# A change to a kernel

A Trainium2 kernel in raw Bass. Each change is traced through the code before it is run; then its result is given, and at the end why.

## The inputs

From the reference program:

~~~python
D_MODEL = 1024
BATCH = 1
SEQ = 256
DEPTH = 2
N_MIXERS = 2
N_POOL_LAYERS = (DEPTH + 1) // 2
N_ATTN_LAYERS = DEPTH // 2
POOL_WINDOWS = (2, 4, 8, 16)
POOL_GROUPS = len(POOL_WINDOWS)
POOL_CH = D_MODEL // POOL_GROUPS
ATTN_PATTERNS = ((128, 1), (512, 4), (2048, 16))
N_ATTN_GROUPS = len(ATTN_PATTERNS)
HEAD_DIM = 64
N_HEADS = D_MODEL // HEAD_DIM
Q_BLOCK = 128
N_EXPERTS = 64
TOP_K = 8
N_EXPERT_GROUPS = 8
TOPK_GROUPS = 4
D_EXPERT = 256
D_SHARED = 256
ROUTED_SCALE = 2.5
EXPERT_ROWS = 256
ALPHA = (2 * DEPTH) ** 0.25
BETA = (8 * DEPTH) ** -0.25
LN_EPS = 1e-5
kernel_name = "hybrid_pool_dilated_attn_moe_deepnorm"
F32 = jnp.float32
_drawn_inputs = setup_inputs
def setup_inputs(seed: int = 0) -> dict:
    key = jax.random.key(seed)
    ks = jax.random.split(key, 22)
    D = D_MODEL
    def nrm(k, shape, std):
        return jax.random.normal(k, shape, F32) * std
    return {
        "x": nrm(ks[0], (BATCH, SEQ, D), 1.0),
        "c": nrm(ks[1], (BATCH, D), 1.0),
        "ada_w": nrm(ks[2], (DEPTH, D, 6 * D), 0.2 * D ** -0.5),
        "ada_b": nrm(ks[3], (DEPTH, 6 * D), 0.02),
        "pool_w_in": nrm(ks[4], (N_POOL_LAYERS, D, D), D ** -0.5),
        "pool_w_grp": nrm(ks[5], (N_POOL_LAYERS, POOL_GROUPS, POOL_CH, POOL_CH), POOL_CH ** -0.5),
        "pool_scale": 1.0 + nrm(ks[6], (N_POOL_LAYERS, D), 0.1),
        "pool_w_out": nrm(ks[7], (N_POOL_LAYERS, D, D), BETA * D ** -0.5),
        "attn_w_in": nrm(ks[8], (N_ATTN_LAYERS, D, N_ATTN_GROUPS * 3 * D), D ** -0.5),
        "attn_w_out": nrm(ks[9], (N_ATTN_LAYERS, D, D), BETA * D ** -0.5),
        "ln1_g": 1.0 + nrm(ks[10], (DEPTH, D), 0.05),
        "ln1_b": nrm(ks[11], (DEPTH, D), 0.02),
        "router_w": nrm(ks[12], (DEPTH, D, N_EXPERTS), D ** -0.5),
        "router_b": nrm(ks[13], (DEPTH, N_EXPERTS), 0.01),
        "exp_w_gu": nrm(ks[14], (DEPTH, N_EXPERTS, D, 2 * D_EXPERT), D ** -0.5),
        "exp_w_down": nrm(ks[15], (DEPTH, N_EXPERTS, D_EXPERT, D), BETA * D_EXPERT ** -0.5),
        "sh_w_gu": nrm(ks[16], (DEPTH, D, 2 * D_SHARED), D ** -0.5),
        "sh_w_down": nrm(ks[17], (DEPTH, D_SHARED, D), BETA * D_SHARED ** -0.5),
        "ln2_g": 1.0 + nrm(ks[18], (DEPTH, D), 0.05),
        "ln2_b": nrm(ks[19], (DEPTH, D), 0.02),
    }
def setup_inputs(seed=0):
    import zlib
    import numpy as np
    out = dict(_drawn_inputs(seed))
    spreads = {}
    factors = {}
    for name, (base, spread) in spreads.items():
        noise = np.random.default_rng([zlib.crc32(name.encode()), seed]).standard_normal(out[name].shape)
        drawn = base * np.exp(spread * noise) if base else spread * noise
        out[name] = __import__('jax').numpy.asarray(drawn.astype(out[name].dtype))
    for name, factor in factors.items():
        out[name] = (out[name] * factor).astype(out[name].dtype)
    return out
~~~

## The kernel

This version passes the check below. Parts that the changes do not touch are left out, as marked.

~~~python
import math
from contextlib import ExitStack
import numpy as np
import concourse.bass as bass
from concourse import mybir
F32 = mybir.dt.float32
F32R = mybir.dt.float32r
BF16 = mybir.dt.bfloat16
I32 = mybir.dt.int32
ALU = mybir.AluOpType
ACT = mybir.ActivationFunctionType
AX = mybir.AxisListType
P = 128
D = 1024
KD = D // P
T = 256
TT = T // P
LAYERS = 2
MODS = 6
SH1, SC1, G2, G1, SH2, SC2 = range(MODS)
SOURCE = {SH1: 0, SC1: 1, G1: 2, SH2: 3, SC2: 4, G2: 5}
POOL_WINDOWS = (2, 4, 8, 16)
NG = 3
DILATIONS = (1, 4, 16)
STEPS = (128, 128, 128)
HD = 64
HEADS = 16
HB = 4
BATCHES = HEADS // HB
BCOL = HB * HD
E = 64
TOPK = 8
EG = 8
TOPG = 4
HID = 256
KH = HID // P
ROUTED_SCALE = 2.5
SLOTS = 64
QUAD = 4
NQ = E // QUAD
OCT = 2 * QUAD
NO = E // OCT
ALPHA = (2 * LAYERS) ** 0.25
EPS = 1e-5
HALF = 512
UNIT = 2048
UNITS = 12
OUTSIDE = 1e30
C_ID, C_TRI, C_SLOT, C_LOW = 0, 128, 256, 320
C_SEL, C_ONE, C_TOKEN_OF_ROW, C_TOKEN = 384, 385, 386, 388
C_WORDS = C_TOKEN + T
SLOT_COLS = 3 * 8 + 2
COL_COND, COL_POOL, COL_BIAS, COL_NORM = 0, 8, 16, 80
COL_WORDS = 128
ADA_SLICES = 2 * MODS * LAYERS
ON_PE = (10, 11, 12, 13, 14, 15)
QUARTERS = 4
QCOL = D // QUARTERS
ON_DVE = (4, 5, 6, 7, 8, 9, 16, 17, 18, 19, 20, 21, 22, 23)
# ... lines 60 to 78 left out
    for it in range(TT):
# ... lines 80 to 88 left out
def slope(g, h):
    n = NG * HEADS
    return float(np.float32(2.0) ** np.float32(-8.0 * (g * HEADS + h + 1) / n))
class Steps:
    def __init__(self, engine, sem):
        self.engine, self.sem, self.n = engine, sem, 0
    def __call__(self, instruction):
        instruction.then_inc(self.sem, 1)
        self.n += 1
        return instruction
    def settle(self):
        self.engine.wait_ge(self.sem, self.n)
def build(nc, a, out):
    ctx = ExitStack()
    with ctx:
        def sb(name, shape, dt=F32):
            return ctx.enter_context(nc.sbuf_tensor(name, shape, dt))
        def sem(name):
            return ctx.enter_context(nc.semaphore(name))
        arena = (nc.sbuf_base + 31) // 32 * 32
        W = sb("weights", [P, UNITS * UNIT])
        M = sb("phase_memory", [P, 12288])
# ... lines 111 to 155 left out
        PS = ctx.enter_context(nc.psum_tensor("psum", [P, 8, HALF], F32))
        ident = cst[:, C_ID:C_ID + P]
        trib, onesb = (cbf[:, n * P:(n + 1) * P] for n in range(2))
        BGU, BD, BG = 4, 5, 7
        def phase(name, byte, shape, dt=F32):
            return nc.alloc_sbuf_tensor_at(name, shape, dt, offset=arena + 4 * UNITS * UNIT + byte)
        def in_route(name, n, shape, dt=F32):
            return nc.alloc_sbuf_tensor_at(name, shape, dt, offset=at_route + 4 * TT * E * n)
# ... lines 164 to 169 left out
        def in_weights(name, unit, shape, dt=F32, byte=0):
            return nc.alloc_sbuf_tensor_at(name, shape, dt, offset=arena + 4 * UNIT * unit + byte)
# ... lines 172 to 182 left out
        HT = phase("hidden_T", 43008, [P, KH, P])
        PT = phase("slots_T", 44032, [P, T], F32R)
# ... lines 185 to 202 left out
        def units(u0, n):
            return W[:, u0 * UNIT:(u0 + n) * UNIT]
# ... lines 205 to 207 left out
        def ada_half(n):
            return n % 2 if ada_slice[n][1] in (G1, G2) else 1 - n % 4 // 2 if 6 <= n < 10 else n % 4 // 2
# ... lines 210 to 216 left out
        def loaded(n):
            return ada_in[ada_place[n]], 16 * ada_place[:n + 1].count(ada_place[n])
        def sum_bank(n):
            return 3 if n >= 17 else 2 if n == 16 else (6, 7, 4, 5)[n - 12] if n >= 12 else 6 + n % 2
        def bank_read(n):
            return n if n >= 16 else 0 if n < 2 else min(n - 1, 12)
        def sums(n):
            return acc[:, n % 2, :] if n >= 16 or n % 4 < 2 or n in (10, 11) else more_sums[:, n % 4 - 2, :]
        def sums_free(n):
            return max(16, n - 1) if n >= 16 else n - 1 if n in (10, 11) else max(4, n - 3)
        def stage_of(n):
            L, kind = ada_slice[n]
            return 2 * L + (kind in (SC2, SH2))
        def quarter_w(i, q):
            return units((0, 1, 4, 5)[q] + 2 * i, 1).rearrange("p (k n) -> p k n", k=KD)
        def shift_bank(q):
            return 6 if q else 5
        def quarter_sums(i, q):
            return acc[:, i, q % 2 * QCOL:(q % 2 + 1) * QCOL]
# ... lines 236 to 238 left out
        def gu_w(s, k):
            return units(6 * (s // 2) + 2 * (k // 4) + s % 2, 1)[:, k % 4 * HALF:(k % 4 + 1) * HALF]
        def dn_w(s):
            return units(6 * (s // 2) + 4 + s % 2, 1).rearrange("p (k n) -> p k n", k=KH)
        FIRST_ORDER = (0, 1, 2, 3, 4, 5, 7, 6)
        def gu_half(n, h):
            return units(6 * n + 2 * h, 2)
        def dn_pair(n):
            return units(6 * n + 4, 2)
        RAW = 4
        RAW_UNITS = (9, 8, None, 10)
        SLICES = 9 * BATCHES + 4
        def slice_w(n):
            if RAW_UNITS[n % RAW] is None:
                return raw_extra[:, :, :]
            return units(RAW_UNITS[n % RAW], 1).rearrange("p (k n) -> p k n", k=KD)
        def proj_banks(n):
            return slice(4 + 2 * (n % 2), 6 + 2 * (n % 2))
        def is_query(n):
            return n < 9 * BATCHES and n % 9 % 3 == 0
# ... lines 259 to 288 left out
        raw_in = [sem(f"slice_in{n}") for n in range(RAW)]
        w_hi, w_lo = sem("slice_high"), sem("slice_low")
        dist_in = sem("dist_in")
        proj_mm, proj_high, proj_copied = sem("proj_mm"), sem("proj_high"), sem("proj_copied")
# ... lines 293 to 319 left out
        def bc_t(v):
            return v[:, None, :].broadcast_to([P, TT, v.shape[-1]])
        FIRST = (BG, BD + 1, BD, BGU)
# ... lines 323 to 332 left out
        def scores_late(h):
            return h % HB == HB - 1 and h // HB < BATCHES - 2
        def out_of_head(h):
            return {HEADS - 5: (0, 1), HEADS - 4: (2, 3), HEADS - 3: (4, 5), HEADS - 2: (6,)}.get(h, ())
        def place(h):
            return h // HB, h % HB // 2, h % 2
        def gemv_of_head(h):
            return (18 + h // 2, h % 2) if h < 10 else (ADA_SLICES - 1, h % 2) if 12 <= h < 14 else None
        def sum_of_head(h):
            return 17 + h // 2 if h % 2 == 0 and 2 <= h <= 10 else ADA_SLICES - 1 if h == HEADS - 2 else None
        def mixer_bank(n, t):
            return ((4, 0), (0, 2), (6, 4), (0, 2))[n][t]
        def hT_bank(m, t):
            return (None, (2, 4), (0, 2), (2, 0))[m][t]
        def shared_bank(L, t):
            return 2 + t
        def hT_chunk(m, t, k):
            return PS[:, hT_bank(m, t) + k // 4, k % 4 * P:(k % 4 + 1) * P]
        def u_bank(half, t):
            return 2 + 2 * half + t
        def z_bank(g):
            return (1, 3, 0, 2)[g]
        def y1_bank(g):
            return (4, 5, 1, 3)[g]
        def tokens_in(v, ks, t):
            return v[:, ks].rearrange("p k (r i) -> p k r i", r=4)[:, :, :, t * 32:(t + 1) * 32]
        def o_in(v, h):
            hb, pair, it = place(h)
            return in_order(v, 2 * hb + pair)[:, 2 * it:2 * it + 2]
        def o_out():
            return PS[:, 2, 0:P].rearrange("p (r i) -> p r i", r=2)
        def tokens_out(t, ks):
            return tmp[:, t, ks.start * P:ks.stop * P].rearrange("p (k r i) -> p k r i", k=4, r=4)
        def in_order(v, k):
            return v[:, k].rearrange("p (i r) -> p r i", r=4)
        def gain(engine, ops, step, n, tiles=range(TT)):
            engine.wait_ge(lnp_in, 32 * (n + 1))
            if n < 3:
                engine.wait_ge(hT_mm, 4 * n + 8)
            if n in (0, 2):
                engine.wait_ge(hi_ready, TT * (n // 2 + 1))
                engine.wait_ge(lo_ready, TT * (n // 2 + 1))
            for t in tiles:
                engine.wait_ge(norm_ready, TT * n + t + 1)
                step(ops.tensor_tensor(x[:, t], x[:, t], lnp[:, 0], ALU.mult))
                step.settle()
                ops.tensor_tensor(x[:, t], x[:, t], lnp[:, 1], ALU.add).then_inc(x_ready[t], 1)
            for t in tiles:
                engine.wait_ge(x_ready[t], n + 1)
        def slice_lower(ops, n):
            ops.tensor_tensor(wr[n % 3][:, 1], slice_w(n), wr[n % 3][:, 0].bitcast(F32), ALU.subtract).then_inc(w_lo, 1)
        @block.sync
        def _(sp):
            def load_ada(n):
                L, s = ada_slice[n]
                sp.dma_start(ada_w(n)[:, :, :] if ada_place[n] in ("S", "X") else ada_w(n), a["ada_w"][L, SOURCE[s], ada_half(n)]).then_inc(loaded(n)[0], 16)
# ... lines 389 to 410 left out
            def shared(L):
                sp.dma_start(shared_gu, a["sh_w_gu"][L].rearrange("(p k) n -> p k n", k=KD)).then_inc(shw_in, 16)
                sp.dma_start(dn_w(3), a["sh_w_down"][L].rearrange("(p k) n -> p k n", k=KH)).then_inc(shw_in, 16)
# ... lines 414 to 417 left out
                def load_gu(n, h):
                    j = slice(h * 2 * UNIT, (h + 1) * 2 * UNIT)
                    sp.dma_start(gu_half(n, h), gu_all[:, n, j]).then_inc(lo.gu_in[n][h], 16)
                def load_dn(e):
                    j = slice(e % 2 * UNIT, (e % 2 + 1) * UNIT)
                    sp.dma_start(dn_pair(e // 2)[:, j], dn_all[:, e // 2, j]).then_inc(lo.dn_in[e // 2], 16)
                def load_first_pair():
                    for h in range(2):
                        load_gu(0, h)
                    sp.dma_start(dn_pair(0), dn_all[:, 0]).then_inc(lo.dn_in[0], 16)
# ... lines 428 to 459 left out
                nw = sp.value_load(waves[0:1, 0:1], min_val=1, max_val=T // SLOTS)
                with sp.If(nw > 1):
                    with sp.Fori(1, nw) as w:
                        with sp.Fori(0, NQ) as q:
                            load_quad(q * 2, w * (2 * NQ) + q * 2)
                return nw
            nw = experts(0)
            def load_slice(n):
                if n < 9 * BATCHES:
                    src = a["attn_w_in"][n % 9, n // 9]
                else:
                    src = a["attn_w_out"][n - 9 * BATCHES]
                sp.dma_start(slice_w(n), src.rearrange("p (k n) -> p k n", k=KD)).then_inc(raw_in[n % RAW], 16)
            GEMV_LOADS = (9, 13, 19, 24, 28, 33, 39)
            pairs = sp.snap(nw * (E // 2))
            before_last = sp.value_load(waves[0:1, 1:2], min_val=E // 2 - 1, max_val=T // SLOTS * (E // 2) - 1)
            halves_before = sp.value_load(waves[0:1, 2:3], min_val=E - 2, max_val=T // SLOTS * E - 2)
            halves = sp.snap(nw * E)
            sp.wait_ge(loops[0].gu_mm, before_last)
            load_ada(12)
            load_ada(13)
            sp.wait_ge(loops[0].dn_mm, halves_before)
            load_ada(14)
            sp.wait_ge(loops[0].gu_mm, pairs)
            load_slice(0)
            load_ada(15)
            load_slice(1)
            sp.wait_ge(loops[0].dn_mm, halves)
            load_slice(3)
            sp.wait_ge(y_read, 2 * TT + 1)
            load_slice(2)
            sp.dma_start(distT[:, :, :], a["dist"].rearrange("p (t n) -> p t n", t=TT)).then_inc(dist_in, 16)
            load_ada(16)
            for n in range(RAW, SLICES):
                if n in GEMV_LOADS:
                    m = 17 + GEMV_LOADS.index(n)
                    sp.wait_ge(ada_acc, m - 10)
                    load_ada(m)
                sp.wait_ge(w_lo, n - RAW + 1)
                load_slice(n)
            sp.wait_ge(w_lo, SLICES)
            sp.wait_ge(o_ready, HEADS)
            shared(1)
            sp.wait_ge(y_ready, 4 * TT)
            experts(1)
            for t in range(TT):
                sp.wait_ge(x_ready[t], 3)
            for i, name in enumerate(("ln2_g", "ln2_b")):
                sp.dma_start(lnp[:, i, :], a[name][1][None, :].broadcast_to([P, D])).then_inc(last_norm_in, 16)
            sp.wait_ge(x_done, 1)
            sp.dma_start(out[0, 0:P, :], x[:, 0, :]).then_inc(out_done, 16)
            for half in range(2):
                c = slice(half * HALF, (half + 1) * HALF)
                sp.wait_ge(x_done, half + 2)
                sp.dma_start(out[0, P:, c], x[:, 1, c]).then_inc(out_done, 16)
            sp.wait_ge(out_done, 48)
        @block.gpsimd
        def _(pool):
            step = Steps(pool, pool_steps)
            G = nc.gpsimd
            def load_norm(n):
                L, s = n // 2, n % 2
                for i, name in enumerate((f"ln{s + 1}_g", f"ln{s + 1}_b")):
                    pool.dma_start(lnp[:, i, :], a[name][L][None, :].broadcast_to([P, D])).then_inc(lnp_in, 16)
            def load_router(L):
                pool.dma_start(rw[:, :, :], a["router_w"][L].rearrange("(p k) e -> p k e", k=KD)).then_inc(rw_in, 16)
            def load_router_bias(L):
                pool.dma_start(rb[:, :], a["router_b"][L][None, :].broadcast_to([P, E])).then_inc(rb_in, 16)
            def load_gate(L, i):
                row = (2, 5)[i]
                pool.dma_start(gate[:, i, :], a["ada_b"][L][None, row * D:(row + 1) * D].broadcast_to([P, D])).then_inc(gate_in[i], 16)
            pool.wait_ge(scale_mm, 4)
            load_gate(0, 0)
            pool.wait_ge(wout_in[1], 16)
            load_router(0)
            load_router_bias(0)
            load_gate(0, 1)
            load_norm(0)
            def shared_hidden(L):
                for t in range(TT):
                    pool.wait_ge(sh_silu, TT * L + t + 1)
                    G.tensor_tensor(hsh[:, t], hsh[:, t], sgs[:, t], ALU.mult).then_inc(sh_h, 1)
            def first_values(L):
                lo = loops[L]
                if L == 0:
                    pool.wait_ge(ada_mm, 1)
                    pool.wait_ge(norm_ready, TT)
                else:
                    pool.wait_ge(norm_ready, TT * 2 + TT)
                G.memset(yw[:, :, :].bitcast(F32), 0.0).then_inc(lo.yl, 1)
                G.memset(PT[:, :].bitcast(F32), 0.0).then_inc(lo.PT, 1)
            first_values(0)
            shared_hidden(0)
            pool.wait_ge(loops[0].h, 3)
            gain(pool, G, step, 0)
            pool.wait_ge(y_read, 4 * TT)
            load_gate(1, 0)
            pool.wait_ge(proj_copied, 1)
            load_norm(1)
            load_gate(1, 1)
            pool.wait_ge(sel_used, 1)
            load_router_bias(1)
            gain(pool, G, step, 1)
            load_norm(2)
            pool.wait_ge(o_ready, HEADS)
            load_router(1)
            first_values(1)
            shared_hidden(1)
            pool.wait_ge(loops[1].h, 3)
            gain(pool, G, step, 2)
        @block.scalar
        def _(act):
            copy = nc.scalar.copy
            act.wait_ge(cols_in, 16)
            nc.scalar.activation(csil[:, :], cols[:, COL_COND:COL_COND + KD], ACT.Silu).then_inc(cond_ready, 1)
            def ada_copy(n):
                act.wait_ge(ada_mm, ON_PE.index(n) + 1)
                if sums_free(n):
                    act.wait_ge(sum_mm, sums_free(n))
                copy(sums(n), PS[:, sum_bank(n), :]).then_inc(ada_copied, 1)
            def modulated(m, t, half, mms):
                act.wait_ge(hT_mm, mms)
                for k in range(4 * half, 4 * half + 4):
                    last = nc.scalar.activation(hT[:, k, t * P:(t + 1) * P], hT_chunk(m, t, k), ACT.Identity,
                                                bias=shiftc[:, m, k:k + 1], scale=scale[:, m, k:k + 1])
                last.then_inc(hT_act, 1)
            for q in range(QUARTERS):
                act.wait_ge(scale_mm, q + 1)
                if q >= 2:
                    act.wait_ge(sum_mm, q - 1)
                copy(quarter_sums(0, q), PS[:, 6, 0:QCOL]).then_inc(quarter_copied, 1)
                if q < 2:
                    act.wait_ge(shift_mm, q + 1)
                    copy(quarter_sums(1, q), PS[:, shift_bank(q), QCOL:2 * QCOL]).then_inc(quarter_copied, 1)
                act.wait_ge(sum_read, q + 1)
                act.wait_ge(hT_mm, q + 1)
                for k in (2 * q, 2 * q + 1):
                    last = nc.scalar.activation(hT[:, k, 0:P], PS[:, 0, k % 2 * P:(k % 2 + 1) * P], ACT.Identity,
                                                bias=shiftc[:, 0, k:k + 1], scale=scale[:, 0, k:k + 1])
                last.then_inc((hq_act, hT_act)[q % 2], 1)
            for half in range(2):
                for t in range(TT):
                    act.wait_ge(u_mm, 2 * half + t + 1)
                    copy(u[:, t, half * HALF:(half + 1) * HALF], PS[:, u_bank(half, t), :]).then_inc(u_act, 1)
            for g in range(4):
                act.wait_ge(z_mm, g + 1)
                copy(zT[:, 2 * g:2 * g + 2, :], PS[:, z_bank(g), :].rearrange("p (k t) -> p k t", k=2)).then_inc(z_act, 1)
            for k in range(KD):
                act.wait_ge(y1_mm, k // 2 + 1)
                nc.scalar.activation(y1T[:, k, :], PS[:, y1_bank(k // 2), (k % 2) * T:(k % 2 + 1) * T], ACT.Copy,
                                     scale=cols[:, COL_POOL + k:COL_POOL + k + 1]).then_inc(y1_act, 1)
            def load_sqrt():
                nc.scalar.activation(unused[:, :], cst[:, C_ONE:C_ONE + 1], ACT.Sqrt)
            def norm(n, tiles=range(TT)):
                for t in tiles:
                    deviation_root(n, t)
                    normalised(n, t)
            def deviation_root(n, t):
                act.wait_ge(var_ready, TT * n + t + 1)
                nc.scalar.activation(rstd[:, t:t + 1], mv[:, t, 1:2], ACT.Sqrt).then_inc(dev_ready, 1)
            def normalised(n, t):
                act.wait_ge(stat_ready, TT * n + t + 1)
                nc.scalar.activation(x[:, t, :], tmp[:, t, :], ACT.Identity, bias=shift[:, t:t + 1],
                                     scale=rstd[:, t:t + 1]).then_inc(norm_ready, 1)
            def moe(L):
                lo = loops[L]
                m = 2 * L + 1
                def slots_act(b, k, bank):
                    return nc.scalar.activation(XgT[b][:, k, :], PS[:, bank, :], ACT.Identity,
                                                bias=shiftc[:, m, k:k + 1], scale=scale[:, m, k:k + 1])
                def high(t):
                    copy(hfs[:, 0, t], x[:, t].rearrange("p (q k) -> p k q", k=KD)).then_inc(hi_ready, 1)
                def shared_parts(t):
                    act.wait_ge(sh_gu, TT * L + t + 1)
                    copy(hsh[:, t], PS[:, shared_bank(L, t), HID:2 * HID])
                    nc.scalar.activation(sgs[:, t], PS[:, shared_bank(L, t), 0:HID], ACT.Silu).then_inc(sh_silu, 1)
                def shared_T(t):
                    act.wait_ge(sh_T, TT * L + t + 1)
                    copy(HTs[:, :, t * P:(t + 1) * P], PS[:, 2, :].rearrange("p (k t) -> p k t", k=KH)[:, :, t * P:(t + 1) * P]).then_inc(sh_HT, 1)
                def sigmoid():
                    act.wait_ge(logits_mm, L + 1)
                    nc.scalar.activation(score[:, :, :], PS[:, BGU, T:T + TT * E].rearrange("p (t e) -> p t e", t=TT), ACT.Sigmoid).then_inc(sig_ready, 1)
                load_sqrt()
                if L == 0:
                    norm(0, (0,))
                    act.wait_ge(sum_read, 8)
                    modulated(m, 0, 0, 4 * m + 1)
                    norm(0, (1,))
                    act.wait_ge(norm_ready, 2)
                    high(0)
                    modulated(m, 1, 0, 4 * m + 3)
# ... lines 651 to 689 left out
                def first_octet(w):
                    for k in (1, 3, 5, 7):
                        act.wait_ge(lo.fill, w * (KD * NO) + FIRST_ORDER.index(k) + 1)
                        slots_act(0, k, FIRST[k % 4]).then_inc(lo.copy_act, 1)
# ... lines 694 to 703 left out
            def slice_high(n):
                if n < SLICES:
                    act.wait_ge(raw_in[n % RAW], 16 * (n // RAW + 1))
                    if n >= 3:
                        act.wait_ge(proj_mm, n - 2)
                    copy(wr[n % 3][:, 0], slice_w(n)).then_inc(w_hi, 1)
            load_sqrt()
            ada_copy(12)
# ... lines 712 to 740 left out
            def mixed_high(b):
                act.wait_ge(o_ready, HB * (b + 1))
                copy(hThi[:, 2 * b:2 * b + 2], mixedT[:, 2 * b:2 * b + 2]).then_inc(hT_act, 1)
# ... lines 744 to 778 left out
        def _(dve):
            step = Steps(dve, dve_steps)
            V = nc.vector
# ... lines 782 to 804 left out
            def ada_final(n):
                dve.wait_ge(sum_mm, n + 1)
                L, kind = ada_slice[n]
                half = ada_half(n)
                if kind in (G1, G2):
                    i = 0 if kind == G1 else 1
                    dve.wait_ge(gate_in[i], 16 * (L + 1))
                    g = gate[:, i, half * HALF:(half + 1) * HALF]
                    V.scalar_tensor_tensor(g, PS[:, sum_bank(n), :], 1.0, g, ALU.add, ALU.add).then_inc(sum_read, 1)
                    return
                m = stage_of(n)
                ks = slice(4 * half, 4 * half + 4)
                at = COL_BIAS + (2 * m + (kind in (SH1, SH2))) * KD + 4 * half
                bias = cols[:, at:at + 4]
                total = PS[:, sum_bank(n), 0:4]
                at = COL_NORM + 2 * (m - 1) * KD + 4 * half
                if kind in (SC1, SC2):
                    step(V.scalar_tensor_tensor(modc[:, :], total, 1.0, bias, ALU.add, ALU.add))
                    step.settle()
                    step(V.tensor_tensor(scale[:, m, ks], modc[:, :], cols[:, at:at + 4], ALU.mult))
                    V.tensor_tensor(shiftc[:, m, ks], modc[:, :], cols[:, at + KD:at + KD + 4], ALU.mult).then_inc(sum_read, 1)
                else:
                    dve.wait_ge(sum_read, n)
                    step(V.tensor_tensor(shiftc[:, m, ks], shiftc[:, m, ks], bias, ALU.add))
                    step.settle()
                    V.tensor_tensor(shiftc[:, m, ks], total, shiftc[:, m, ks], ALU.add).then_inc(sum_read, 1)
# ... lines 831 to 890 left out
            def centre(t):
                V.scalar_tensor_tensor(tmp[:, t], tmp[:, t], mv[:, t, 0:1], lnp[:, 0], ALU.subtract, ALU.mult).then_inc(centred, 1)
            def inverse(t):
                dve.wait_ge(dev_ready, TT * 3 + t + 1)
                step(V.reciprocal(rstd[:, t:t + 1], rstd[:, t:t + 1]))
            def finish(t, c):
                dve.wait_ge(centred, t + 1)
                step.settle()
                V.scalar_tensor_tensor(x[:, t, c], tmp[:, t, c], rstd[:, t:t + 1], lnp[:, 1, c], ALU.mult, ALU.add).then_inc(x_done, 1)
# ... lines 900 to 1000 left out
                        step(V.tensor_tensor(sel[:, :, :], sel[:, :, :], w3x[:, :, :, i], ALU.subtract))
                        step.settle()
                dve.wait_ge(rank_mm, L + 1)
                step(V.scalar_tensor_tensor(rank[:, :, :], PS[:, BGU, 0:TT * E].rearrange("p (t e) -> p t e", t=TT), 1.0,
                                            mask[:, :, :], ALU.add, ALU.mult))
                step(V.tensor_reduce(most[:, :], PS[:, BGU, TT * E:(TT + 1) * E], AX.X, ALU.max))
                step.settle()
                step(V.tensor_scalar(more[:, :], most[:, :], float(SLOTS), 1.0, ALU.is_gt, ALU.add))
                step.settle()
                step(V.scalar_tensor_tensor(more[:, :], most[:, :], 2.0 * SLOTS, more[:, :], ALU.is_gt, ALU.add))
                step.settle()
                step(V.scalar_tensor_tensor(more[:, :], most[:, :], 3.0 * SLOTS, more[:, :], ALU.is_gt, ALU.add))
                step.settle()
                V.tensor_scalar(waves[:, 1:2], more[:, :], float(E // 2), -1.0, ALU.mult, ALU.add)
                V.tensor_scalar(waves[:, 2:3], more[:, :], float(E), -2.0, ALU.mult, ALU.add)
                copy(waves[:, 0:1], more[:, :]).then_inc(waves_ready, 1)
                dve.wait_ge(waves_ready, L + 1)
            def slot_matrix(lo, b, first):
                r = rank[:, :, bass.ds(first, OCT)] if not isinstance(first, int) else rank[:, :, first:first + OCT]
                V.tensor_tensor(Pm[b][:, :, :].rearrange("p t (e s) -> p t e s", e=OCT), r[:, :, :, None].broadcast_to([P, TT, OCT, SLOTS]),
                                cst[:, C_SLOT:C_SLOT + SLOTS][:, None, None, :].broadcast_to([P, TT, OCT, SLOTS]), ALU.is_equal).then_inc(lo.P, 1)
            def slot_matrix_bf16(lo, b, first, filled):
                w = w3x[:, :, bass.ds(first, OCT), :] if not isinstance(first, int) else w3x[:, :, first:first + OCT, :]
                copy(wtok[:, b, :, 0:3 * OCT].rearrange("p t (e i) -> p t e i", i=3), w)
                dve.wait_ge(lo.P, filled)
                copy(Pmb[b][:, :, :], Pm[b][:, :, :].bitcast(F32)).then_inc(lo.Pb, 1)
            def moe(L):
                lo = loops[L]
                m = 2 * L + 1
                def slots_dve(b, k, bank):
                    return V.tensor_scalar(XgT[b][:, k, :], PS[:, bank, :], scale[:, m, k:k + 1], shiftc[:, m, k:k + 1], ALU.mult, ALU.add)
                def lower_h(t):
                    dve.wait_ge(hi_ready, TT * L + t + 1)
                    V.tensor_tensor(hfs[:, 1, t], x[:, t].rearrange("p (q k) -> p k q", k=KD), hfs[:, 0, t].bitcast(F32), ALU.subtract).then_inc(lo_ready, 1)
                dve.wait_ge(sum_read, (10, 24)[L])
                modulated(m, 0, 1, 4 * m + 2)
                lower_h(0)
                modulated(m, 1, 1, 4 * m + 4)
                lower_h(1)
                dve.wait_ge(logits_T_mm, L + 1)
                copy(lgT[:, :], PS[:, BGU, 0:T]).then_inc(logits_T, 1)
                route(L)
                if L == 0:
                    ada_final(10)
                    ada_final(11)
                dve.wait_ge(sh_gu, TT * (L + 1))
                V.memset(negmax[:, :], 0.0).then_inc(lo.h, 1)
                def pair(it, i, last_octet, next_matrix):
                    n = it * 8 + i
                    dve.wait_ge(lo.silu, n + 1)
                    V.tensor_tensor(hx[:, :], sg[:, :], PS[:, BGU, HID:2 * HID], ALU.mult).then_inc(lo.h, 1)
                    dve.wait_ge(lo.tr, n + 1)
                    for j in range(2):
                        s = slice(j * SLOTS, (j + 1) * SLOTS)
                        c = 3 * (2 * (i % 4) + j)
                        V.tensor_reduce(wslot[s, :], slot_cols[s, c:c + 3], AX.X, ALU.add)
                    last = V.tensor_tensor(PT[:, :], cst[:, C_TOKEN:C_TOKEN + T], slot_cols[:, 3 * OCT:3 * OCT + 1].broadcast_to([P, T]), ALU.is_equal)
                    last.then_inc(lo.PT, 1)
                    if not last_octet:
                        dve.wait_ge(lo.fill, n * 2 + 9)
                        slots_dve(1 - i // 4, 2 * (i % 4), BG).then_inc(lo.copy_dve, 1)
                    dve.wait_ge(lo.PT, n + 2)
                    for half in range(2):
                        dve.wait_ge(lo.yh, n * 2 + (half + 1))
                        c = slice(half * HALF, (half + 1) * HALF)
                        V.scalar_tensor_tensor(yw[:, 1, c], PS[:, BD + half, :], wslot[:, 0:1], yw[:, 0, c].bitcast(F32),
                                               ALU.mult, ALU.subtract).then_inc(lo.yl, 1)
                    if i % 4 == 3 and next_matrix is not None:
                        slot_matrix(lo, i // 4, next_matrix(i // 4))
                        slot_matrix_bf16(lo, i // 4, next_matrix(i // 4), it * 2 + (i // 4 + 3))
                nw = dve.value_load(waves[0:1, 0:1], min_val=1, max_val=T // SLOTS)
                with dve.Fori(0, nw) as w:
                    V.tensor_scalar(rank[:, :, :], rank[:, :, :], -float(SLOTS), None, ALU.add).then_inc(lo.rank, 1)
                    dve.wait_ge(lo.rank, w + 1)
                    slot_matrix(lo, 0, 0)
                    for k in (0, 2, 4, 6):
                        dve.wait_ge(lo.fill, w * (KD * NO) + FIRST_ORDER.index(k) + 1)
                        slots_dve(0, k, FIRST[k % 4]).then_inc(lo.copy_dve, 1)
                    slot_matrix(lo, 1, OCT)
                    for b in range(2):
                        slot_matrix_bf16(lo, b, b * OCT, w * NO + (b + 1))
                    with dve.Fori(0, NO // 2 - 1) as g:
                        for i in range(8):
                            pair(w * (NO // 2) + g, i, False, lambda b: dve.snap(g * (2 * OCT) + (b + 2) * OCT))
                    for i in range(8):
                        pair(w * (NO // 2) + (NO // 2 - 1), i, i >= 4, None)
                    dve.wait_ge(lo.Pb, w * NO + NO)
                return nw
            norm(0)
            nw = moe(0)
            norm(1, nw)
            def slice_low(n):
                if n < SLICES:
                    dve.wait_ge(w_hi, n + 1)
                    slice_lower(V, n)
            slice_low(0)
            for n in range(12, 16):
                ada_final(n)
            dve.wait_ge(sum_read, 16)
            for t in range(TT):
                dve.wait_ge(hT_mm, 8 + 2 * t + 2)
                for k in range(4, 8):
                    last = V.tensor_scalar(tmp[:, t, k * P:(k + 1) * P], hT_chunk(2, t, k), scale[:, 2, k:k + 1], shiftc[:, 2, k:k + 1],
                                           ALU.mult, ALU.add)
                last.then_inc(h_ready, 1)
                for half in range(2):
                    ks = slice(4 * half, 4 * half + 4)
                    dve.wait_ge(hT_act, 5 + 2 * t + half)
                    V.tensor_tensor(tokens_in(hTlo, ks, t), tokens_out(t, ks), tokens_in(hThi, ks, t).bitcast(F32), ALU.subtract).then_inc(hT_dve, 1)
            def projected(n):
                hb, j = n // 9, n % 9
                dve.wait_ge(proj_high, n + 1)
                at = qkv[:, hb % 2, j // 3, j % 3].rearrange("p (c t) -> p c t", c=2)
                V.scalar_tensor_tensor(at, PS[:, proj_banks(n), T:2 * T], HD ** -0.5 if is_query(n) else 1.0, at,
                                       ALU.mult, ALU.add).then_inc(proj_copied, 1)
            slice_low(1)
            slice_low(2)
            for n in range(9):
                projected(n)
                if n in (1, 2):
                    gemv(16, n - 1)
                if n == 5:
                    ada_final(16)
                if n in (5, 6):
                    gemv(17, n - 5)
                slice_low(n + 3)
            ada_final(17)
            dve.wait_ge(dist_in, 16)
            def head_scores(h):
                hb, pair, it = place(h)
                dve.wait_ge(s_mm, h + 1)
                for j in range(2):
                    for g, (c0, c1) in enumerate(((0, 256), (256, 384), (384, 512))):
                        last = V.scalar_tensor_tensor(PS[:, j, c0:c1], distT[:, it, c0:c1], -slope(g, hb * HB + 2 * pair + j),
                                                      PS[:, j, c0:c1], ALU.mult, ALU.add)
                last.then_inc(s_biased, 1)
                dve.wait_ge(s_biased, h + 1)
                for j in range(2):
                    V.tensor_reduce(negmax[:, j:j + 1], PS[:, j, :], AX.X, ALU.max, negate=True).then_inc(max_ready, 1)
            def softmax_inverse(h):
                dve.wait_ge(p_exp, 2 * (h + 1))
                V.reciprocal(zinv[:, :], zsum[:, :]).then_inc(z_ready, 1)
            def mixed_low(b):
                dve.wait_ge(hT_act, 8 + b + 1)
                two = slice(2 * b, 2 * b + 2)
                V.tensor_tensor(hTlo[:, two], mixedT[:, two], hThi[:, two].bitcast(F32), ALU.subtract).then_inc(hT_dve, 1)
            head_scores(0)
            softmax_inverse(0)
            for h in range(HEADS):
                before, after = proj_of_head(h)
                early = h < HEADS - 1 and not scores_late(h)
                for n in before:
                    projected(n)
                if early:
                    head_scores(h + 1)
                dve.wait_ge(t_mm, h + 1)
                copy(pT[:, 1], PS[:, 3, :]).then_inc(pT_dve, 1)
                if early:
                    softmax_inverse(h + 1)
                for n in before:
                    slice_low(n + 3)
                if h >= HEADS - HB and gemv_of_head(h) is not None:
                    gemv(*gemv_of_head(h))
                for n in after:
                    projected(n)
                if (n := sum_of_head(h)) is not None:
                    ada_final(n)
                dve.wait_ge(o_mm, h + 1)
                if h < HEADS - HB:
                    copy(o_in(mixedT, h), o_out()).then_inc(o_ready, 1)
                else:
                    dve.wait_ge(hT_act, h)
                    V.tensor_tensor(o_in(hTlo, h), o_out(), o_in(hThi, h).bitcast(F32), ALU.subtract).then_inc(o_ready, 1)
                if scores_late(h):
                    head_scores(h + 1)
                    softmax_inverse(h + 1)
                if h == HEADS - HB - 2:
                    for b in range(BATCHES - 2):
                        mixed_low(b)
                if h == HEADS - HB - 1:
                    mixed_low(BATCHES - 2)
                if h == HEADS - HB:
                    slice_low(SLICES - 1)
                for n in after:
                    slice_low(n + 3)
                if gemv_of_head(h) is not None and h < HEADS - HB:
                    gemv(*gemv_of_head(h))
            norm(2)
            nw = moe(1)
            last_norm(nw)
        @block.tensor
        def _(pe):
            mm = nc.tensor.matmul
            def ada(n):
                pe.wait_ge(*loaded(n))
                if bank_read(n):
                    pe.wait_ge(sum_read, bank_read(n))
                for k in range(KD):
                    cg = 32 * (k % 4)
                    last = mm(PS[cg:cg + 32, sum_bank(n), :], crep[:, k, :], ada_w(n)[:, k, :], start=k < 4, stop=k >= 4, tile_position=(0, cg))
                last.then_inc(ada_mm, 1)
            def ada_sum(n):
                on_pe = n in ON_PE
                if on_pe:
                    pe.wait_ge(ada_copied, ON_PE.index(n) + 1)
                else:
                    pe.wait_ge(ada_acc, ON_DVE.index(n) + 1)
                if bank_read(n):
                    pe.wait_ge(sum_read, bank_read(n))
                one = cst[:, C_SEL:C_SEL + 1] if on_pe else cst[:, C_ONE:C_ONE + 1]
                if ada_slice[n][1] in (G1, G2):
                    mm(PS[:, sum_bank(n), :], one.broadcast_to([P, P]), sums(n), start=True, stop=True).then_inc(sum_mm, 1)
                    return
                for k in range(4):
                    last = mm(PS[:, sum_bank(n), k:k + 1], sums(n)[:, k * P:(k + 1) * P], one, start=True, stop=True)
                last.then_inc(sum_mm, 1)
            def transpose_h(m, t):
                if m:
                    pe.wait_ge(norm_ready, TT * (m - 1) + t + 1)
                for k in range(KD):
                    chunk = hT_chunk(m, t, k)
                    if m == 2:
                        chunk = chunk.rearrange("p (r i) -> p i r", r=4)
                    last = nc.tensor.transpose(chunk, x[:, t, k::KD], ident)
                    if k % 4 == 3:
                        last.then_inc(hT_mm, 1)
# ... lines 1227 to 1251 left out
            def keep_clock(count, bank):
                for _ in range(count):
                    mm(PS[:, bank, :], onesb, onesb[:, 0:1].broadcast_to([P, HALF]), start=True, stop=True)
# ... lines 1255 to 1284 left out
            for g in range(4):
# ... lines 1286 to 1291 left out
                last.then_inc(z_mm, 1)
            ada_sum(4)
            for g in range(4):
                pe.wait_ge(z_act, g + 1)
# ... lines 1296 to 1299 left out
                last.then_inc(y1_mm, 1)
            ada_sum(5)
            for t in range(TT):
                for half in range(2):
# ... lines 1304 to 1312 left out
                for n in (6 + 2 * t, 7 + 2 * t):
                    ada_sum(n)
            def moe(L):
                lo = loops[L]
# ... lines 1317 to 1375 left out
                if L == 0:
                    ada(11)
                    ada_sum(10)
                    ada_sum(11)
                shared_down(1, 0)
                def gather(b, k, bank):
# ... lines 1382 to 1389 left out
                            for s in range(2):
                                last = mm(PS[:, 2 * t + half, :], PT[:, t * P:(t + 1) * P], yw[:, s, half * HALF:(half + 1) * HALF],
                                          start=False, stop=True, skip_group_check=True)
                            if done is not None:
                                last.then_inc(done, 1)
                def gate_up(it, i, last_octet):
                    n = it * 8 + i
                    ob, pair, ws = i // 4, i % 4, 2 * (i % 2)
                    copied = n + 8 - i if last_octet else n + 4
                    def products(ks):
                        for k in ks:
                            for j in range(2):
                                s0 = (2 * pair + j) * SLOTS
                                last = mm(PS[j * SLOTS:(j + 1) * SLOTS, BGU, :], XgT[ob][:, k, s0:s0 + SLOTS], gu_w(ws + j, k),
                                          start=k == 0, stop=k == KD - 1, tile_position=(0, j * SLOTS))
                        return last
                    if pair == 0:
                        pe.wait_ge(lo.copy_dve, copied - 1)
                        pe.wait_ge(lo.copy_act, copied)
                    else:
                        pe.wait_ge(lo.copy_act, copied)
                    pe.wait_ge(lo.gu_in[i % 2][0], it * 64 + 16 * (i // 2 + 1))
                    pe.wait_ge(lo.h, n + 1)
                    products(range(4)).then_inc(lo.gu_half, 1)
                    pe.wait_ge(lo.gu_in[i % 2][1], it * 64 + 16 * (i // 2 + 1))
                    products(range(4, 6))
                    if pair == 0:
                        pe.wait_ge(lo.copy_dve, copied)
                    products(range(6, KD)).then_inc(lo.gu_mm, 1)
                def scatter_pair(it, i, done=None):
                    n = it * 8 + i
                    pe.wait_ge(lo.yl, n * 2 + 3)
                    pe.wait_ge(lo.PT, n + 2)
                    scatter(done)
                def down(it, i, last_octet):
                    n = it * 8 + i
                    ob, pair, ws = i // 4, i % 4, 2 * (i % 2)
                    slots = slice(pair * 2 * SLOTS, (pair + 1) * 2 * SLOTS)
                    copied = n + 8 - i if last_octet else n + 4
                    if not last_octet:
                        if pair == 0:
                            pe.wait_ge(lo.P, it * 2 + (ob + 2))
                        pe.wait_ge(lo.copy_dve, copied)
                        gather(1 - ob, 2 * pair, BG)
                    pe.wait_ge(lo.h, n + 2)
                    for k in range(KH):
                        nc.tensor.transpose(PS[:, BD, k * P:(k + 1) * P], hx[:, k::KH], ident)
                    if pair == 0:
                        pe.wait_ge(lo.Pb, it * 2 + (ob + 1))
                    for t in range(TT):
                        last = mm(slot_cols, Pmb[ob][:, t, slots], wtok[:, ob, t, :], start=t == 0, stop=t == TT - 1)
                    last.then_inc(lo.tr, 1)
                    if not last_octet:
                        gather(1 - ob, 2 * pair + 1, BGU)
                    pe.wait_ge(lo.dn_in[i % 2], it * 64 + 16 * (i // 2 + 1 + i % 2))
                    pe.wait_ge(lo.HT, n + 1)
                    pe.wait_ge(lo.PT, n + 2)
                    for half in range(2):
                        for k in range(KH):
                            for j in range(2):
                                last = mm(PS[j * SLOTS:(j + 1) * SLOTS, BD + half, :], HT[:, k, j * SLOTS:(j + 1) * SLOTS],
                                          dn_w(ws + j)[:, k, half * HALF:(half + 1) * HALF],
                                          start=k == 0, stop=k == KH - 1, tile_position=(0, j * SLOTS))
                        last.then_inc(lo.dn_mm, 1)
                def first_octet(w):
                    pe.wait_ge(lo.P, w * NO + 1)
                    pe.wait_ge(lo.yl, w * E + 1)
                    pe.wait_ge(lo.h, w * (E // 2) + 1)
                    for k in FIRST_ORDER:
                        if k >= 4:
                            pe.wait_ge((lo.copy_dve, lo.copy_act)[k % 2], w * (E // 2) + (k - 2) // 2)
                        gather(0, k, FIRST[k % 4])
                shared_down(1, 1)
                pe.wait_ge(lo_ready, TT * (L + 1))
                pe.wait_ge(sum_read, (12, 24)[L])
                pe.wait_ge(waves_ready, L + 1)
                nw = pe.value_load(waves[0:1, 0:1], min_val=1, max_val=T // SLOTS)
                with pe.Fori(0, nw) as w:
                    first_octet(w)
                    gate_up(w * (NO // 2), 0, False)
                    with pe.Fori(0, NO // 2 - 1) as g:
                        for i in range(8):
                            it = w * (NO // 2) + g
                            down(it, i, False)
                            gate_up(it + (i + 1) // 8, (i + 1) % 8, False)
                            scatter_pair(it, i)
                    for i in range(8):
                        it = w * (NO // 2) + (NO // 2 - 1)
                        down(it, i, i >= 4)
                        if i < 7:
                            gate_up(it, i + 1, i >= 3)
                        scatter_pair(it, i, lo.accumulated if i == 7 else None)
            moe(0)
            for n in range(12, 16):
                ada(n)
            ada_sum(12)
            ada_sum(13)
            transpose_h(2, 0)
            ada_sum(14)
            ada_sum(15)
            transpose_h(2, 1)
            pe.wait_ge(sum_read, 16)
            keep_clock(20, 6)
            def three(out, parts, first, last):
                mm(out, *parts(0, 0), start=first, stop=False)
                mm(out, *parts(1, 0), start=False, stop=False)
                return mm(out, *parts(0, 1), start=False, stop=last)
            def project(n):
                j = n % 9
                if n >= 2:
                    pe.wait_ge(proj_copied, n - 1)
                if n == 0:
                    pe.wait_ge(sum_read, 16)
                    pe.wait_ge(hT_act, 7)
                    pe.wait_ge(hT_dve, 7)
                pe.wait_ge(w_lo, n + 1)
                w = wr[n % 3]
                for c in range(2):
                    for k in range(KD):
                        if n == 0 and c == 0 and k == 4:
                            pe.wait_ge(hT_act, 8)
                            pe.wait_ge(hT_dve, 8)
                        cols = slice(c * P, (c + 1) * P)
                        both = PS[:, proj_banks(n).start + c, :]
                        if j % 3 < 2:
                            mm(both, w[:, 0, k, cols], hparts[:, :, k, :], start=k == 0, stop=False)
                            last = mm(both[:, 0:T], w[:, 1, k, cols], hThi[:, k, :], start=False, stop=k == KD - 1)
                        else:
                            mm(both, hThi[:, k, cols], w[:, :, k, :], start=k == 0, stop=False)
                            last = mm(both[:, 0:T], hTlo[:, k, cols], w[:, 0, k, :], start=False, stop=k == KD - 1)
                last.then_inc(proj_mm, 1)
            def out_project(c):
                q, k = c // 2, c % 2
                n = 9 * BATCHES + q
                pe.wait_ge(w_lo, n + 1)
                if c < 6:
                    pe.wait_ge(hT_act, 8 + q + 1)
                    pe.wait_ge(hT_dve, 8 + q + 1)
                else:
                    pe.wait_ge(o_ready, HEADS - HB + 2 * (c - 5))
                w = wr[n % 3][:, :, :, :].rearrange("p w k n -> p w (k n)").rearrange("p w (k n) -> p w k n", k=2)
                for t in range(TT):
                    for half in range(2):
                        def parts(ph, pw):
                            return (hThi, hTlo)[ph][:, c, t * P:(t + 1) * P], w[:, pw, k, half * HALF:(half + 1) * HALF]
                        last = three(PS[:, mixer_bank(2, t) + half, :], parts, c == 0, c == KD - 1)
                        if c == KD - 1:
                            last.then_inc(y_ready, 1)
                if k == 1 and c < KD - 1:
                    last.then_inc(proj_mm, 1)
            for n in range(9):
                project(n)
                if n in (4, 8):
                    ada_sum(16 + n // 8)
            def scores(h):
                hb, pair, it = place(h)
                if h % HB == 0:
                    pe.wait_ge(proj_copied, 9 * (hb + 1))
                if h:
                    pe.wait_ge(p_exp, 2 * h)
                own = slice(pair * T + it * P, pair * T + (it + 1) * P)
                for g in range(NG):
                    keys = slice(pair * T, (pair + 1) * T) if g == 0 else own
                    c0 = 0 if g == 0 else T + (g - 1) * P
                    for j in range(2):
                        r = slice(j * HD, (j + 1) * HD)
                        last = mm(PS[:, j, c0:c0 + keys.stop - keys.start], qkv[r, hb % 2, g, 0, own], qkv[r, hb % 2, g, 1, keys],
                                  start=True, stop=True, tile_position=(j * HD, 0))
                last.then_inc(s_mm, 1)
            scores(0)
            for h in range(HEADS):
                hb, pair, it = place(h)
                before, after = proj_of_head(h)
                for n in before:
                    project(n)
                if h < HEADS - 1 and not scores_late(h):
                    scores(h + 1)
                if h == 0:
                    pe.wait_ge(sum_read, 18)
                if h:
                    pe.wait_ge(pT_act, h)
                    pe.wait_ge(pT_dve, h)
                    pe.wait_ge(o_ready, h)
                    if sum_of_head(h - 1) is not None:
                        pe.wait_ge(sum_read, sum_of_head(h - 1) + 1)
                for j in range(2):
                    pe.wait_ge(p_ready, 2 * h + j + 1)
                    for c in range(4):
                        last = nc.tensor.transpose(PS[:, 2 + j, c * P:(c + 1) * P], sp_[:, j, c * P:(c + 1) * P], ident)
                last.then_inc(t_mm, 1)
                for n in after:
                    project(n)
                for c in out_of_head(h):
                    if c == 0:
                        pe.wait_ge(proj_copied, 9 * BATCHES)
# ... lines 1585 to 1587 left out
                if sum_of_head(h) is not None:
                    ada_sum(sum_of_head(h))
                for c in range(4):
                    for j in range(2):
# ... lines 1592 to 1601 left out
_INS = ["x", "c", "ada_w", "ada_b", "pool_w_in", "pool_w_grp", "pool_scale", "pool_w_out", "attn_w_in", "attn_w_out",
# ... lines 1603 to 1605 left out
    def p_k(w, width):
        n = w.shape[1] // width
        return w.reshape(P, KD, n, width).transpose(2, 0, 1, 3).reshape(n, P, KD * width)
    def k_p(w, width):
        n = w.shape[1] // width
        return w.reshape(KD, P, n, width).transpose(2, 1, 0, 3).reshape(n, P, KD * width)
# ... lines 1612 to 1617 left out
    def by_column(w):
        return w.reshape(P, KD)
# ... lines 1620 to 1643 left out
def kernel(**inputs):
# ... lines 1645 to 1650 left out
    for name, value in packed({**{n: np.asarray(inputs[n]) for n in _INS}, **constant_arrays()}).items():
        value = np.ascontiguousarray(value)
        arrays[f"in_{name}"] = value
        aps[name] = nc.dram_tensor(f"in_{name}", value.shape, mybir.dt.from_np(value.dtype), kind="ExternalInput").ap()
    out = nc.dram_tensor("out_x", (1, T, D), mybir.dt.float32, kind="ExternalOutput").ap()
# ... lines 1656 to 1659 left out
~~~

## The check

Each version is built for the chip and then run in the instruction-level simulator with its race detector on. The run must end, and the outputs must be finite and agree with the reference within bounds. A version can fail by a data race, a semaphore race, a deadlock, NaN or inf, wrong values, a read of memory that it has not written, or a refusal by the build. The simulator fills memory that was never written with NaN and refuses most reads of bytes that still belong to an earlier tile.

## Change 1, to the kernel above

~~~diff
--- before.py
+++ after.py
@@ -552,6 +552,8 @@
             shared_hidden(0)
             pool.wait_ge(loops[0].h, 3)
             gain(pool, G, step, 0)
+            pool.wait_ge(w_hi, 1)
+            slice_lower(G, 0)
             pool.wait_ge(y_read, 4 * TT)
             load_gate(1, 0)
             pool.wait_ge(proj_copied, 1)
@@ -1093,7 +1095,6 @@
                 if n < SLICES:
                     dve.wait_ge(w_hi, n + 1)
                     slice_lower(V, n)
-            slice_low(0)
             for n in range(12, 16):
                 ada_final(n)
             dve.wait_ge(sum_read, 16)
@@ -1103,6 +1104,7 @@
                     last = V.tensor_scalar(tmp[:, t, k * P:(k + 1) * P], hT_chunk(2, t, k), scale[:, 2, k:k + 1], shiftc[:, 2, k:k + 1],
                                            ALU.mult, ALU.add)
                 last.then_inc(h_ready, 1)
+            for t in range(TT):
                 for half in range(2):
                     ks = slice(4 * half, 4 * half + 4)
                     dve.wait_ge(hT_act, 5 + 2 * t + half)
@@ -1113,6 +1115,7 @@
                 at = qkv[:, hb % 2, j // 3, j % 3].rearrange("p (c t) -> p c t", c=2)
                 V.scalar_tensor_tensor(at, PS[:, proj_banks(n), T:2 * T], HD ** -0.5 if is_query(n) else 1.0, at,
                                        ALU.mult, ALU.add).then_inc(proj_copied, 1)
+            dve.wait_ge(w_lo, 1)
             slice_low(1)
             slice_low(2)
             for n in range(9):
@@ -1482,11 +1485,9 @@
             moe(0)
             for n in range(12, 16):
                 ada(n)
-            ada_sum(12)
-            ada_sum(13)
+            for n in range(12, 16):
+                ada_sum(n)
             transpose_h(2, 0)
-            ada_sum(14)
-            ada_sum(15)
             transpose_h(2, 1)
             pe.wait_ge(sum_read, 16)
             keep_clock(20, 6)
~~~

### Trace

1. Hunks in order.
- Pool: after `gain(pool, G, step, 0)`, adds `pool.wait_ge(w_hi, 1)` and `slice_lower(G, 0)`. It reads `slice_w(0)` (unit 9) and `wr[0][:,0]`, writes `wr[0][:,1]`, and increments `w_lo`.
- DVE: removes `slice_low(0)` and its `w_hi >= 1` wait.
- DVE: splits the tile loop. Both `tmp` products and `h_ready` come first, then four subtractions into `hTlo` on `hT_dve`.
- DVE: adds `dve.wait_ge(w_lo, 1)` before `slice_low(1)`.
- PE: `ada_sum(14)` and `ada_sum(15)` (banks 4, 5) move ahead of `transpose_h(2, 0)` (banks 0, 1).

2. Is the Pool operation legal? All three operands are SBUF: a weight unit, and two halves of `wr[0]`. No PSUM is touched, which the Trainium skill forbids to GpSimd. A two-input `tensor_tensor` with ALU work already runs there (`hsh * sgs`). Each core handles its own 16 partitions and no input was written by an earlier Pool instruction, so the missing barrier between Q7 cores has nothing to break. The operation may block against DVE on the shared port, which costs time only.

3. Who produces the inputs? `copy(wr[n % 3][:, 0], slice_w(n)).then_inc(w_hi, 1)` on ACT follows `act.wait_ge(raw_in[0], 16)`. `w_hi >= 1` therefore covers both the loaded slice and the high part.

4. Can the output land on live MoE memory? The placement of `wr` is left out. `load_slice(0)` is issued after `gu_mm >= pairs`, so every gate/up product is finished. The printed ACT tail starts with `load_sqrt()` and then `ada_copy(12)`, which needs `ada_mm >= 3`; that comes from `ada(12)` on PE after `moe(0)`. The actual `slice_high(0)` call is in omitted lines. If it follows that printed copy, Pool also follows all PE work of the MoE and the DVE writes that PE waited for (`lo.yl`, `lo.PT`). DVE's residual uses `tmp` and `x`. `tmp` is written later while `wr[0]` waits for `project(0)`, so those two are not one buffer.

5. Does `w_lo` stay attributable? Pool raises it 0 to 1. DVE waits for 1 before `slice_low(1)` raises it to 2, then `slice_low(2)` to 3. A wait for 1 can be met only by Pool, and a wait for 2 implies Pool finished. SP's `load_slice(4)` waits `w_lo >= 1` before refilling unit 9. `project(0)` waits `w_lo >= 1`. `slice_high(3)` waits `proj_mm >= 1`, so `wr[0]` is reused only after Pool's read and PE's read. At the end the count is still SLICES = 40, because one increment moved and none was added.

6. Can Pool's wait close a cycle? Pool has finished `gain` 0 and its `x_ready` increments by then. Its next printed duties are `load_gate(1, 0)`, which first matters for the gate sum at n = 16, and `load_norm(1)`, already behind `proj_copied >= 1`. `slice_high(0)` needs only `raw_in[0]`, and SP gets there from PE counts. DVE waits `w_lo >= 1` after its `hT_dve` work, and that also needs only ACT and Pool. No printed edge returns to Pool.

7. Does the DVE split starve anyone? t=0 waits `hT_mm >= 10`, t=1 waits 12. PE reaches 12 through `transpose_h(2, 1)`, which waits only `norm_ready >= 4`, not `hT_act` or `hT_dve`. Then the subtractions wait `hT_act` 5, 6, 7, 8. ACT receives `h_ready` 1 and 2 no later in program order relative to the subtractions. `tmp[:, 0]` and `tmp[:, 1]` are disjoint, so t=1's product does not destroy t=0's values. For t=1 DVE reads bank 3, k 4 to 7, while ACT's half 0 is bank 2. `hT_dve` still reaches 8 for `project(0)`.

8. Does the moved `ada_sum` hang? `ada_sum(14)` waits `ada_copied >= 5` and `sum_read >= 12`; n=15 waits 6 and 12. The sum_read value was reached in layer 0 (`pe.wait_ge(sum_read, (12, 24)[L])`). The copies need `ada_mm` 5 and 6, from `ada(14)` and `ada(15)` issued earlier, and `sum_mm` 11 and 12, already met. A hang needs ACT to wait for `transpose_h(2, 0)` before `ada_copy(14)`; that order is in omitted lines. DVE's `ada_final(12..15)` precede all its `hT` work and none needs a transpose. Nothing printed shows a cycle, though this stays the open point.

9. PSUM banks. Sums 12 to 15 use 6, 7, 4, 5; the transposes use 0 to 3. `ada_copied` orders ACT's reads of banks 4 and 5 before their sums overwrite them. DVE reads each after `sum_mm >= n + 1`. `keep_clock(20, 6)` stays behind `sum_read >= 16`.

10. Weighing. The riskiest new access is Pool's write of `wr[0][:, 1]`, ordered before by `w_hi >= 1` and after by `w_lo >= 1` on PE, DVE and SP. The remaining risk is ACT's unseen order around `ada_copy(14)`, a possible deadlock and not an established one. The forecast is that the version passes.

Verdict before the run: it passes the check (chance of passing: 80 in 100).

### Result

The version passed the check. It also gave the right result on a Trainium2 chip.

## Why change 1 passed

A near version failed with a semaphore race:

~~~text
SemaphoreRace: DVE (I-2851) increments semaphore 193:slice_low from 1 to 2 and is not ordered after SP (I-304)'s wait for it >= 1, which can be met by Pool (I-595) (incremented it to 1) and also by this update: on hardware the wait may pass after either.
~~~

From that version to this one:

~~~diff
--- before.py
+++ after.py
@@ -1116,4 +1116,5 @@
                 V.scalar_tensor_tensor(at, PS[:, proj_banks(n), T:2 * T], HD ** -0.5 if is_query(n) else 1.0, at,
                                        ALU.mult, ALU.add).then_inc(proj_copied, 1)
+            dve.wait_ge(w_lo, 1)
             slice_low(1)
             slice_low(2)
~~~

The fragile place is the moved lower part of slice 0. Pool now makes the first increment of `w_lo` with `slice_lower(G, 0)`, while DVE makes the later ones with `slice_low(1)` and `slice_low(2)`. Two engines therefore raise one counter, and a wait for 1 must mean Pool's work alone.

`dve.wait_ge(w_lo, 1)` secures that. DVE cannot raise the count to 2 until Pool has raised it to 1.

The near version lacks only that line. Its message says that SP's wait for `>= 1` can be met by Pool (I-595) and also by DVE's update (I-2851), which is not ordered after SP's wait. `slice_low(1)` waits only for ACT's `w_hi` of 2, so DVE could go first. SP's wait is likely the one before `load_slice(4)`, which refills unit 9 while Pool may still read it. `project(0)` on PE also waits for 1 and could read an unwritten `wr[0][:, 1]`; that damage on a chip is not run.

Before the change one engine made every increment, in program order, with `slice_low(0)` first. The rule for `>=` waits like these, with every increment 1, is that an increment which a wait did not count must be ordered after that wait or after the increments that it counted.

The other end is held by `pool.wait_ge(w_hi, 1)`, which follows ACT's copy and the slice's arrival.

The trace in hindsight. Step 5 decided it: it took `w_lo` from 0 to 1 on Pool, then to 2 and 3 on DVE, and tied the meaning of 1 to the added DVE wait. The near version's message confirms that this line carries the case.

Step 4, on the placement of `wr`, and step 8, on ACT's order around `ada_copy(14)`, rested on left-out lines. The pass in the simulator settles that the run ends and that no race shows there. The run on the chip adds a right result for the moved sums and for Pool's operation.

To carry over. When one increment of a counting semaphore moves to another engine, check that the next increment is ordered after the moved one, or after every wait for the low value; otherwise a wait for the low value can be met by the wrong work.
